# A change to a kernel

A Trainium2 kernel in raw Bass. Each change is traced through the code before it is run; then its result is given, and at the end why.

## The inputs

From the reference program:

~~~python
D_MODEL = 1024
BATCH = 1
SEQ = 512
DEPTH = 1
CHUNK = 64
Q_BLOCK = 128
SB_HEADS = 8
SB_HD = 64
SB_DIM = SB_HEADS * SB_HD
ML_HEADS = 4
ML_HD = 128
ML_DIM = ML_HEADS * ML_HD
CONV_W = 4
MEM_LEN = 256
MEM_HEADS = 4
MEM_HD = 128
MEM_DIM = MEM_HEADS * MEM_HD
N_BRANCH = 3
N_KEYS = 128
N_EXPERTS = N_KEYS * N_KEYS
PEER_HEADS = 8
PEER_QDIM = 256
PEER_HALF = PEER_QDIM // 2
PEER_TOPK = 16
PEER_BLOCK = 128
EPS = 1e-6
IN_COLS = 3 * SB_DIM + 3 * ML_DIM + 2 * ML_HEADS + ML_DIM + MEM_DIM + N_BRANCH * D_MODEL
kernel_name = "hybrid_stickbreak_mlstm_memxattn_peer"
_drawn_inputs = setup_inputs
def setup_inputs(seed: int = 0) -> dict:
    key = jax.random.key(seed)
    ks = jax.random.split(key, 26)
    def nrm(k, shape, scale):
        return jax.random.normal(k, shape, jnp.float32) * scale
    L = DEPTH
    return {
        "x": nrm(ks[0], (BATCH, SEQ, D_MODEL), 1.0),
        "mem": nrm(ks[1], (BATCH, MEM_LEN, D_MODEL), 1.0),
        "g_mix": 1.0 + nrm(ks[2], (L, D_MODEL), 0.1),
        "w_in": nrm(ks[3], (L, D_MODEL, IN_COLS), D_MODEL ** -0.5),
        "b_igate": nrm(ks[4], (L, ML_HEADS), 0.1),
        "b_fgate": 3.0 + nrm(ks[5], (L, ML_HEADS), 0.5),
        "conv_w": nrm(ks[6], (L, CONV_W, 2 * ML_DIM), 0.5),
        "conv_b": nrm(ks[7], (L, 2 * ML_DIM), 0.02),
        "ml_norm_g": 1.0 + nrm(ks[8], (L, ML_HD), 0.1),
        "mem_norm_g": 1.0 + nrm(ks[9], (L, D_MODEL), 0.1),
        "w_mem_kv": nrm(ks[10], (L, D_MODEL, 2 * MEM_DIM), D_MODEL ** -0.5),
        "q_norm_g": 1.0 + nrm(ks[11], (L, MEM_HD), 0.1),
        "k_norm_g": 1.0 + nrm(ks[12], (L, MEM_HD), 0.1),
        "w_sb_o": nrm(ks[13], (L, SB_DIM, D_MODEL), SB_DIM ** -0.5),
        "w_ml_o": nrm(ks[14], (L, ML_DIM, D_MODEL), ML_DIM ** -0.5),
        "w_mem_o": nrm(ks[15], (L, MEM_DIM, D_MODEL), MEM_DIM ** -0.5),
        "b_gate": nrm(ks[16], (L, N_BRANCH * D_MODEL), 0.1),
        "w_out": nrm(ks[17], (L, D_MODEL, D_MODEL), D_MODEL ** -0.5),
        "g_ffn": 1.0 + nrm(ks[18], (L, D_MODEL), 0.1),
        "w_peer_q": nrm(ks[19], (L, D_MODEL, PEER_HEADS * PEER_QDIM), D_MODEL ** -0.5),
        "peer_k1": nrm(ks[20], (L, PEER_HEADS, N_KEYS, PEER_HALF), PEER_HALF ** -0.5),
        "peer_k2": nrm(ks[21], (L, PEER_HEADS, N_KEYS, PEER_HALF), PEER_HALF ** -0.5),
        "peer_u": nrm(ks[22], (L, N_EXPERTS, D_MODEL), D_MODEL ** -0.5),
        "peer_v": nrm(ks[23], (L, N_EXPERTS, D_MODEL), 0.5),
    }
def setup_inputs(seed=0):
    import zlib
    import numpy as np
    out = dict(_drawn_inputs(seed))
    spreads = {}
    factors = {'b_igate': 64.0, 'conv_b': 3.348, 'q_norm_g': 3.16, 'k_norm_g': 3.259}
    for name, (base, spread) in spreads.items():
        noise = np.random.default_rng([zlib.crc32(name.encode()), seed]).standard_normal(out[name].shape)
        drawn = base * np.exp(spread * noise) if base else spread * noise
        out[name] = __import__('jax').numpy.asarray(drawn.astype(out[name].dtype))
    for name, factor in factors.items():
        out[name] = (out[name] * factor).astype(out[name].dtype)
    return out
~~~

## The kernel

This version passes the check below. Parts that the changes do not touch are left out, as marked.

~~~python
from contextlib import ExitStack
import concourse.bass as bass
import numpy as np
from concourse import mybir
F32 = mybir.dt.float32
F32R = mybir.dt.float32r
BF16 = mybir.dt.bfloat16
U32 = mybir.dt.uint32
ALU = mybir.AluOpType
ACT = mybir.ActivationFunctionType
AX = mybir.AxisListType
P = 128
T = 512
TT = T // P
D = 1024
KD = D // P
MEM = 256
MT = MEM // P
SBH, SBD = 8, 64
MLH = 4
NH = 4
HD = 128
BANK = 512
# ... lines 24 to 29 left out
NKEYS = 128
NEG = -3.0e38
GT = 8
PAIR = 2
# ... lines 34 to 40 stand in the diff
N_GATE = N_TOP + PER_BLOCK * (NBLK // 4)
PAIRS = SBH // 2
MASKED = -1.0e30
EARLY = (N_GATE + 8, N_GATE + 12, N_GATE + 16)
SPREAD = 128.0
KEEP = 1.0 - 1.0 / SPREAD
I_T, I_IF, I_N, I_KV, I_G, I_BR, I_OUT, I_PQ = 4, 20, 21, 37, 41, 65, 77, 85
NT = I_IF - I_T
ITEMS = 101
V_AT = (37, 39, 41, 43)
GATES_IN_KV = 4
# ... lines 52 to 66 stand in the diff
        return n - I_T + 1
    if n in V_AT:
        return 38 + V_AT.index(n)
# ... lines 70 to 75 stand in the diff
C_MIX, C_MEM, C_FFN, C_BGATE, C_CONVW, C_CONVB, C_MLG, C_QG, C_KG, NCOLS = 0, 8, 16, 24, 48, 80, 88, 89, 90, 91
def at_least(eng, sem, value):
    if isinstance(value, int) and value <= 0:
        return
    eng.wait_ge(sem, value)
def build(nc, A, out, gates_dram, pre_dram, acts_dram):
    ctx = ExitStack()
    with ctx:
        def sb(name, cols, dt=F32, rows=P):
            return ctx.enter_context(nc.sbuf_tensor(name, [rows, cols], dt))
        def sem(name):
            return ctx.enter_context(nc.semaphore(name))
# ... lines 88 to 92 left out
        cols = sb("cols", NCOLS)
        qg_scaled = sb("qg_scaled", 1)
        bif = sb("bif", 2, rows=4)
        sums = sb("sums", 64)
        roots = sb("roots", 64)
        rstd = sb("rstd", 64)
        key_cols = sb("key_cols", 32)
# ... lines 100 to 109 left out
        def carve_r(name, at, size):
            return carve(name, at, size, F32R)
# ... lines 112 to 116 left out
        projT = carve("projT", 22528, 8192)
        sb_v = carve("sb_v", 30720, 2048)
# ... lines 119 to 128 left out
        memT_r = carve_r("memT_r", 46096, 4096)
        tri_r = carve_r("tri_r", 50704, P)
        ones_r = carve_r("ones_r", 50832, P)
        mask = carve("mask", 50960, P)
        ident_bf = carve("ident_bf", 51088, P, BF16)
# ... lines 134 to 139 stand in the diff
        mem_k = carve("mem_k", 3072, 1024)
        mem_v = carve("mem_v", 4096, 1024)
        qk_squares = carve("qk_squares", 0, 3072)
        lk_hi = carve_r("lk_hi", 0, 2 * CAUSAL)
        lk_lo = carve_r("lk_lo", 45072, 2 * CAUSAL)
# ... lines 145 to 180 left out
        xs3 = xs.rearrange("p (t d) -> p t d", d=D)
        mems3 = mems.rearrange("p (t d) -> p t d", d=D)
        def parts(x, k, t):
            return x.rearrange("p (w k t) -> p w k t", w=2, k=k, t=t)
        xr4 = parts(xT_r, KD, T)
        mr4 = parts(memT_r, KD, MEM)
        gr4 = parts(merged_r, KD, T)
        hr4 = parts(hT_r, KD, T)
        h3 = h_res.rearrange("p (t d) -> p t d", d=D)
        hs3 = h_scaled.rearrange("p (t d) -> p t d", d=D)
# ... lines 191 to 199 stand in the diff
        ml_v4 = ml_v.rearrange("p (t h c) -> p t h c", t=TT, c=HD + 1)
        ml_o3 = ml_o.rearrange("p (t c) -> p t c", c=512)
        mem_q3 = mem_q.rearrange("p (t c) -> p t c", c=512)
        mem_k3 = mem_k.rearrange("p (t c) -> p t c", c=512)
        mem_v3 = mem_v.rearrange("p (t c) -> p t c", c=512)
        mem_qT3 = mem_qT.rearrange("p (h t) -> p h t", t=T)
        mem_kT3 = mem_kT.rearrange("p (h t) -> p h t", t=MEM)
# ... lines 207 to 221 left out
        S_X, S_Q, S_K, S_ML, S_H = 0, 6, 22, 30, 46
# ... lines 223 to 253 left out
        iota3 = iota_exp.bitcast(BF16).rearrange("p (k t) -> p k t", t=PAIR)
        ps = ctx.enter_context(nc.psum_tensor("ps", [P, 8 * BANK], F32))
        def bank(b, n=1):
            return ps[:, b * BANK:(b + n) * BANK]
# ... lines 258 to 272 stand in the diff
        squared, rooted = sem("squared"), sem("rooted")
        turned, xT_hi, xT_out, memT_hi, memT_out = (
            sem("turned"), sem("xT_hi"), sem("xT_out"), sem("memT_hi"), sem("memT_out"))
# ... lines 276 to 283 stand in the diff
        pre_out, sig_done, br_used, gated = sem("pre_out"), sem("sig_done"), sem("br_used"), sem("gated")
        pre_stored = [sem(f"pre_stored{s}") for s in range(2)]
        pre_back = [sem(f"pre_back{s}") for s in range(4)]
# ... lines 287 to 289 left out
        conv_done, silu_done, x_far = sem("conv_done"), sem("silu_done"), sem("x_far")
# ... lines 291 to 304 left out
        h_rooted, h_normed, hT_done, hT_hi, hT_out = (
            sem("h_rooted"), sem("h_normed"), sem("hT_done"), sem("hT_hi"), sem("hT_out"))
# ... lines 307 to 321 left out
        def wait_low_w(eng, n, made_by_dve=1):
            if isinstance(n, int):
                made_by_dve = sum(d < n for d in DVE_LOW)
            if isinstance(n, int) and n in DVE_LOW:
                eng.wait_ge(w_lo_dve, made_by_dve + 1)
            elif not isinstance(n, int) or n >= 0:
                eng.wait_ge(w_lo_ready, n + (1 - made_by_dve))
# ... lines 329 to 335 left out
        def _(pool):
# ... lines 337 to 351 left out
            def keep_causal(buf, done):
# ... lines 353 to 356 left out
                ins.then_inc(done, 1)
            def low_ws(base, count):
                def four(o, m):
                    for q in range(m):
                        n = base + q
                        pool.wait_ge(w_hi_ready, o * 4 + n)
                        pool.wait_ge(item_done, o * 4 + (n - 1))
                        pool.tensor_tensor(wr4[:, n % 2, 1, :], raw3[:, n % 4, :], wr4[:, n % 2, 0, :].bitcast(F32),
                                           ALU.subtract).then_inc(w_lo_ready, 1)
                if count >= 4:
                    with pool.Fori(0, count // 4) as o:
# ... lines 368 to 384 stand in the diff
            low_ws(I_G + GATES_IN_KV, 14)
            for h in range(MLH):
                pool.wait_ge(e_ready, h + 1)
                keep_causal(ew[h], e_masked)
            low_ws(I_G + 18, I_PQ - 1 - I_G - 18)
            pool.wait_ge(h_normed, TT)
            low_ws(I_PQ, ITEMS - I_PQ)
            pool.wait_ge(w_lo_ready, ITEMS - len(DVE_LOW))
            pool.iota(iota3, pattern=[[1, NKEYS], [0, PAIR]], base=0, channel_multiplier=0,
                      allow_small_or_imprecise_dtypes=True).then_inc(const_made, 1)
            for n in range(N_TOP):
                pool.wait_ge(u_hi, n + 1)
                pool.tensor_tensor(u2[n % 4][:, 1, :], u_raw[n % 4], u2[n % 4][:, 0, :].bitcast(F32),
                                   ALU.subtract).then_inc(u_lo, 1)
        @block.sync
        def _(sp):
            def load_x(i):
                sp.dma_start(xs3[:, i, :], A["x"][i * P:(i + 1) * P, :]).then_inc(x_in[i], 16)
            def load_item(n, s, skip=0, made_by_dve=1):
# ... lines 404 to 438 stand in the diff
            for m in range(24):
                while loaded <= gate_at(m) + 4:
                    load_item(loaded, loaded % 4)
# ... lines 442 to 446 left out
                if m == 20:
                    sp.wait_ge(s_ready, MLH)
                    sp.dma_start(xa3, A["x"].rearrange("(t p) d -> p t d", p=P)).then_inc(xa_in, 16)
# ... lines 450 to 473 left out
            sp.dma_start(keysT3, A["keysT"]).then_inc(keys_in, 16)
            load_items(I_PQ + 4, ITEMS, len(DVE_LOW))
            def load_u(n, s):
                if not isinstance(n, int) or n >= 4:
                    wait_low_u(sp, n - 4)
                sp.dma_start(u_raw[s], A["u"][n]).then_inc(u_in[s], 16)
            def load_v(n, s):
                at_least(sp, v_lo, n - 3)
                sp.dma_start(vr[:, s, :], A["v"][n]).then_inc(v_in[s], 16)
# ... lines 483 to 493 left out
            sp.wait_ge(item_done, I_OUT)
# ... lines 495 to 556 left out
            for h in range(2):
                c_ = slice(h * BANK, (h + 1) * BANK)
                sp.wait_ge(flushed, TT + h)
                sp.dma_start(out[(TT - 1) * P:TT * P, c_], h3[:, TT - 1, c_]).then_inc(stored, 16)
            sp.wait_ge(stored, 16 * (TT + 1))
        @block.tensor
        def _(pe):
            def turn(dst, src, rows_=P):
                return pe.transpose(dst, src, ident[0:rows_, 0:rows_])
            def take_item(n, made_by_dve=1):
# ... lines 567 to 600 stand in the diff
                high_ready(n)
                t_part(s, b, act, 0)
                take_item(n, made_by_dve)
                t_part(s, b, act, 1)
            def n_item(n, s, j, b0, act, tiles, made=(None, None)):
                for w in range(2):
# ... lines 607 to 610 left out
                    if made[w] is not None:
                        pe.wait_ge(made[w], j + 1)
# ... lines 613 to 617 left out
                    ins.then_inc((hi_used, item_done)[w], 1)
            pe.wait_ge(const_set, 3)
            for i in range(WARM_PRODUCTS):
                pe.matmul(bank(0)[:, 0:P], neg_ones[:, :], neg_ones[:, :], start=True, stop=True)
            pe.wait_ge(const_set, CONSTS)
            pe.wait_ge(const_made, 4)
            def turn_x(i, k):
# ... lines 625 to 675 stand in the diff
                    pe.wait_ge(k_out, MT)
                elif b == 1:
                    pe.wait_ge(proj_out, NT)
# ... lines 679 to 681 left out
                for j in range(4):
                    n = I_N + 4 * b + j
                    n_item(n, n % 2, j, 4 * (1 - b % 2), xr4, TT)
            pe.wait_ge(n_out, 3 * TT)
# ... lines 686 to 692 stand in the diff
            pe.wait_ge(n_out, 4 * TT + MT)
            pe.wait_ge(sb_consts, 5)
            def turn_rows():
                pe.wait_ge(thr_made, 1)
                pe.wait_ge(y_out, PAIRS - 1)
                for i, r in enumerate((r_a, r_m)):
# ... lines 699 to 711 left out
            def sb_scores(p):
# ... lines 713 to 717 left out
                for h in range(2):
                    for kt in range(TT):
                        ins = pe.matmul(causal(h, kt)[:, 0:P], ident_bf, mask_bf, start=False, stop=False,
                                        skip_group_check=True)
                ins.then_inc(z_ready, 1)
            def sb_suffix(h):
                for w, made in enumerate((keep_hi, keep_lo)):
                    pe.wait_ge(made, h + 1)
                    for kt in range(TT):
                        upto = TT if h < 2 else min(kt + 2, TT)
                        for k2 in range(kt, upto):
                            behind = rest_r if h >= 2 and kt else ones_r
                            ins = pe.matmul(causal(h % 2, kt, k2), tri_r if k2 == kt else behind,
                                            part(lkr[w][h % 2], k2), start=False, stop=w == 1 and k2 == upto - 1,
                                            skip_group_check=True)
# ... lines 733 to 876 left out
            out_part(2, 3, hi_used).then_inc(item_done, 1)
            out_part(3, 2).then_inc(out_tile, 1)
            out_part(3, 3, hi_used).then_inc(item_done, 1)
# ... lines 880 to 905 left out
            for k in range(KD):
                if k == 2:
                    pe.wait_ge(hT_out, 1)
                    for t in range(TT):
                        turn_block(t, KD - 1)
                pe.wait_ge(hT_hi, k + 1)
                ins = pe.matmul(bank(0), wr4[:, I_PQ % 2, 0, k * P:(k + 1) * P], hr4[:, 0, k, :], start=k == 0, stop=False)
# ... lines 913 to 933 stand in the diff
            def turn_lists(t):
                pe.wait_ge(list_ready, t + 1)
                at_least(pe, list_out, t)
                for n in range(3):
                    ins = turn(bank(2)[:, n * P:(n + 1) * P], lists[t % 2].out[:, n, :])
                ins.then_inc(list_turned, 1)
            def up(n, s, first=0, last=16):
# ... lines 941 to 964 left out
            pe.wait_ge(hT_out, KD)
# ... lines 966 to 1017 left out
        def _(act):
            steps = [0]
            def link(ins):
                steps[0] += 1
                ins.then_inc(act_step, 1)
                act.wait_ge(act_step, steps[0])
            act.wait_ge(const_set, CONSTS)
            act.activation(roots[:, 60:61], eps_col[:, :], ACT.Sqrt)
            act.wait_ge(const_made, 4)
            for dst, src in ((tri_r, neg_tri[:, :]), (ones_r, neg_ones[:, :]), (ident_bf, ident[:, :]), (mask_bf, mask)):
                act.activation(dst, src, ACT.Copy).then_inc(sb_consts, 1)
            def square_x(i):
                act.wait_ge(x_in[i], 16)
                link(act.activation(work[:, 0:D], xs3[:, i, :], ACT.Square, accum_out=sums[:, i:i + 1]))
# ... lines 1032 to 1092 stand in the diff
            high_w(I_N + 2, (I_N + 2) % 4)
            act.activation(r_abs, r_abs, ACT.Ln, bias=1.0).then_inc(if_ln, 1)
            for b in range(4):
                for j in range(4):
                    n = I_N + 4 * b + j + 2
                    if n > I_N + 2:
                        high_w(n, n % 4)
# ... lines 1100 to 1104 left out
            act.activation(roots[:, S_Q:S_ML], sums[:, S_Q:S_ML], ACT.Sqrt, bias=eps_col[:, :],
                           scale=1.0 / HD).then_inc(qk_rooted, 1)
# ... lines 1107 to 1118 left out
            def hi_part(h):
                act.wait_ge(keep_ready, h + 1)
                act.activation(lkr[0][h % 2], lk[h % 2], ACT.Copy).then_inc(keep_hi, 1)
# ... lines 1122 to 1129 left out
            for p in range(PAIRS):
# ... lines 1131 to 1138 left out
                if p == 0:
                    act.wait_ge(rows_made, 1)
                    act.activation(r_m, r_m, ACT.Exp, scale=-1.0).then_inc(thr_made, 1)
            for h in range(MLH):
                act.wait_ge(d_ready, h + 1)
                act.activation(ew[h], ew[h], ACT.Exp, scale=-1.0).then_inc(e_ready, 1)
# ... lines 1145 to 1154 left out
            act.activation(roots[:, S_ML:S_H], sums[:, S_ML:S_H], ACT.Sqrt, bias=eps_col[:, :],
                           scale=1.0 / HD).then_inc(ml_factors, 1)
# ... lines 1157 to 1171 left out
            for h in range(NH):
# ... lines 1173 to 1178 left out
                elif h == 2:
                    for q in range(MLH):
                        act.wait_ge(mlT_done, q + 1)
                        act.activation(yT[1][:, q, :], bank(q), ACT.Copy,
                                       scale=cols[:, C_MLG:C_MLG + 1]).then_inc(mlT_out, 1)
# ... lines 1184 to 1197 left out
            def merged_hi(q):
                act.wait_ge(gated, 10 + 2 * q)
                act.activation(merged_r[:, q * D:(q + 1) * D], mergedT[:, q * D:(q + 1) * D], ACT.Copy,
                               scale=1.0 / SPREAD).then_inc(m_hi, 1)
# ... lines 1202 to 1212 left out
            def square_h(b, t):
                c_ = S_H + 4 * (1 - b) + t
                act.wait_ge(h_out, b * TT + t + 1)
                return act.activation(junk[:, 0:BANK], h3[:, t, b * BANK:(b + 1) * BANK], ACT.Square,
                                      accum_out=sums[:, c_:c_ + 1])
# ... lines 1218 to 1226 left out
            def root_h(t):
                c_ = slice(S_H + t, S_H + t + 1)
                link(square_h(1, t))
                act.activation(roots[:, c_], sums[:, c_], ACT.Sqrt, bias=sums[:, S_H + 8 + t:S_H + 9 + t],
                               scale=1.0 / (D * SPREAD * SPREAD)).then_inc(h_rooted, 1)
            def scale_h(t):
                act.wait_ge(h_factors, t + 2)
                for b in range(2):
                    half = slice(b * BANK, (b + 1) * BANK)
                    act.activation(hs3[:, t, half], hs3[:, t, half], ACT.Copy,
                                   scale=rstd[:, S_H + t:S_H + t + 1]).then_inc(h_scaled_act, 1)
# ... lines 1238 to 1286 left out
            def gate_copy(g, i):
                act.wait_ge(gate_done, g + 1)
                act.activation(stage4[:, i // 4 % 2, :, (i % 4) * GT:(i % 4 + 1) * GT],
                               bank(2 + 2 * (i % 4 % 3), 2).rearrange("p (q k) -> p k q", k=NKEYS),
                               ACT.Copy).then_inc(gate_out, 1)
# ... lines 1292 to 1309 left out
            def prepare(n, s):
                act.wait_ge(v_in[s], (n - s) * 4 + 16 if isinstance(n, int) else n * 4 + (16 - 4 * s))
                at_least(act, down_done, n - 3)
                act.activation(v2[s][:, 0, :], vr[:, s, :], ACT.Copy, scale=KEEP).then_inc(v_hi, 1)
                act.wait_ge(w_full, n + 1)
                act.activation(w2[:, s, 0, :], wf[:, s % 2, :], ACT.Copy, scale=1.0 / SPREAD).then_inc(w_hi, 1)
# ... lines 1316 to 1329 left out
        def _(dve):
            steps = [0]
            def link(ins):
                steps[0] += 1
                ins.then_inc(dve_step, 1)
                dve.wait_ge(dve_step, steps[0])
            dve.wait_ge(const_made, 4)
            dve.tensor_tensor(rest_r, neg_ones[:, :], neg_tri[:, :], ALU.subtract).then_inc(sb_consts, 1)
            def low_w(n):
                dve.wait_ge(w_hi_ready, max(n, 1))
# ... lines 1340 to 1400 stand in the diff
            def square_keys():
                dve.wait_ge(k_out, MT)
                link(dve.tensor_tensor(qk_squares[:, 2048:3072], mem_k, mem_k, ALU.mult))
                dve.tensor_reduce(sums[:, S_K:S_ML], qk_squares[:, 2048:3072].rearrange("p (g c) -> p g c", c=HD), AX.X,
                                  ALU.add).then_inc(qk_squared, 1)
            dve.wait_ge(row_in, 16)
            link(dve.tensor_copy(rstd_b.rearrange("q (t p) -> q t p", p=P), rstd_p.rearrange("q (p t) -> q t p", p=P)))
            def conv(g):
                dve.wait_ge(proj_out, g + 1)
# ... lines 1410 to 1413 left out
                for k in range(3):
                    lag = 3 - k
                    ins = dve.scalar_tensor_tensor(out=y_[:, lag:T], in0=x_[:, 0:T - lag], scalar=w[k],
                                                   in1=y_[:, lag:T], op0=ALU.mult, op1=ALU.add)
                    if k < 2:
                        link(ins)
# ... lines 1420 to 1434 stand in the diff
            low_w(I_IF + 1)
            dve.wait_ge(item_done, I_N)
            dve.tensor_tensor(r_zero, bank(0)[32:32 + MLH, :], rstd_b[32:32 + MLH, :], ALU.mult).then_inc(if_rows, 1)
            dve.tensor_tensor(r_max, bank(0)[0:MLH, :], rstd_b[0:MLH, :], ALU.mult).then_inc(if_rows, 1)
            dve.wait_ge(if_ln, 1)
            link(dve.tensor_scalar(r_f, r_zero, bif[:, 1:2], 0.0, ALU.add, ALU.min))
# ... lines 1441 to 1446 left out
            dve.tensor_tensor(r_m, r_b, r_max, ALU.add).then_inc(rows_made, 1)
            natural = [sb_v3, None, ml_o3, mem_q3]
            for b in range(4):
                dve.wait_ge(item_done, I_N + 4 * b + 4)
# ... lines 1451 to 1463 left out
            def take_gate(m):
                dve.wait_ge(item_done, gate_at(m) + 1)
# ... lines 1466 to 1468 left out
            for m in range(3):
                take_gate(m)
                low_w(I_KV + 3 + 2 * m)
                if m == 0:
                    dve.wait_ge(n_out, 4 * TT)
                    link(dve.tensor_tensor(qk_squares[:, 0:2048], mem_q, mem_q, ALU.mult))
                    dve.tensor_reduce(sums[:, S_Q:S_K], qk_squares[:, 0:2048].rearrange("p (g c) -> p g c", c=HD), AX.X,
                                      ALU.add).then_inc(qk_squared, 1)
            dve.wait_ge(item_done, V_AT[3] + 1)
# ... lines 1478 to 1483 left out
            def norm_q():
# ... lines 1485 to 1487 left out
                dve.tensor_tensor(q_, q_, spread(rstd[:, S_Q:S_K], 16, HD), ALU.mult).then_inc(qk_normed, 1)
            def norm_k():
                k_ = mem_k.rearrange("p (g c) -> p g c", c=HD)
                dve.tensor_tensor(k_, k_, spread(rstd[:, S_K:S_ML], 8, HD), ALU.mult).then_inc(qk_normed, 1)
# ... lines 1492 to 1664 left out
            def add_x(b, t):
                c_ = slice(b * BANK, (b + 1) * BANK)
                dve.tensor_tensor(h3[:, t, c_], bank(4 * b + t), xa3[:, t, c_], ALU.add).then_inc(h_out, 1)
            def times_g(b, t):
                c_ = slice(b * BANK, (b + 1) * BANK)
                dve.wait_ge(h_out, b * TT + t + 1)
                dve.tensor_tensor(hs3[:, t, c_], h3[:, t, c_], g_line[:, c_], ALU.mult)
            def factor_h(t):
                c_ = slice(S_H + t, S_H + t + 1)
# ... lines 1674 to 1779 left out
            def take_lists(t):
                c_ = slice(t * P, (t + 1) * P)
# ... lines 1782 to 1868 left out
            for h in range(2):
                c_ = slice(h * BANK, (h + 1) * BANK)
# ... lines 1871 to 1873 left out
def layouts(I):
    def f(n):
        return np.asarray(I[n])
    def cols(v):
# ... lines 1878 to 1923 left out
~~~

## The check

Each version is built for the chip and then run in the instruction-level simulator with its race detector on. The run must end, and the outputs must be finite and agree with the reference within bounds. A version can fail by a data race, a semaphore race, a deadlock, NaN or inf, wrong values, a read of memory that it has not written, or a refusal by the build. The simulator fills memory that was never written with NaN and refuses most reads of bytes that still belong to an earlier tile. The race detector takes semaphore waits and drains, with what follows from them, as order. Queue order serves between TensorE's matmuls and transposes, except in the row-tile case below; on another engine it does not order a compute instruction's write after an earlier compute instruction's read, whatever the distance. It also counts as data races, when nothing orders them, two engines on one PSUM bank and 32-partition quadrant, reads included; two matmuls from different row tiles of one tiling mode into one bank and quadrant; and two Pool instructions in which different Q7 cores both read or both write the same 16 partitions, the cores being counted from each operand's start partition. A wait on an engine's compute instruction covers its earlier compute instructions. Most reads of SBUF or PSUM bytes last written under another tensor's name are refused, padding included.

## Change 1, to the kernel above

~~~diff
--- before.py
+++ after.py
@@ -34,7 +34,7 @@
 BLK = 32
 NBLK = T // BLK
 CH = 4
-WARM_PRODUCTS = 7
+WARM_PRODUCTS = 9
 NCH = NKEYS // CH
 RING, N_PRE = 0, NKEYS
 N_TOP, PER_BLOCK = 60, 12
@@ -52,15 +52,17 @@
 GATE_ASIDE = 5
 def gate_bank(m):
     return 6 if m == GATE_ASIDE else 7
-DVE_LOW = (0, I_IF + 1) + tuple(I_KV + d for d in (1, 3, 5, 7)) + (I_PQ - 1,)
+DVE_LOW = (I_IF + 1,) + tuple(I_KV + d for d in (1, 3, 5, 7)) + (I_PQ - 1,)
 MIX_LOW = len(DVE_LOW) - 1
 def gate_at(m):
     return I_KV + 1 + 2 * m if m < GATES_IN_KV else I_G + m
+T_AT = (0, 1, 2, 3, 5, 7, 9) + tuple(range(11, 20))
+K_AT = (4, 6, 8, 10)
 def weights_of(n):
-    if n < I_T:
-        return 34 + n
+    if n in K_AT:
+        return 34 + K_AT.index(n)
     if n < I_IF:
-        return (n - I_T + 8) % NT
+        return (T_AT.index(n) + 8) % NT
     if n == I_IF:
         return n - I_T
     if n < I_KV:
@@ -70,6 +72,7 @@
     return 42 + (n - I_KV - 1) // 2 if n < I_G + GATES_IN_KV else n + 1
 SCORES_AFTER = {1: (0,), 3: (1, 2), 5: (3, 4), 7: (5, 6), 9: (7, 8), 11: (9, 10), 13: (11, 12), 14: (13,), 15: (14,)}
 CONV_AFTER = {4: 0, 7: 1, 10: 2, 13: 3}
+SILU_BEHIND = {10: 0, 15: 1, 18: 2, 21: 3}
 SILU_AFTER = {(2, 0): 4, (2, 1): 5, (3, 0): 6, (3, 2): 7}
 EXP_AFTER, TURN_AFTER = (12, 24, 36, 49), (22, 35, 47, 56)
 SCORE_SLOTS = 8
@@ -134,6 +137,7 @@
         mask_bf = carve("mask_bf", 51152, P, BF16)
         rest_r = carve_r("rest_r", 51216, P)
         rstd_b = carve("rstd_b", 51344, T)
+        w_y = carve_r("w_y", 36880, 4096)
         rstd_p = carve("rstd_p", 31744, T)
         mem_qT = carve("mem_qT", 0, 2048)
         mem_kT = carve("mem_kT", 2048, 1024)
@@ -191,9 +195,11 @@
         xa3 = x_again.rearrange("p (t d) -> p t d", d=D)
         raw3 = w_raw.rearrange("p (s c) -> p s c", c=D)
         wr4 = w_r.rearrange("p (s w c) -> p s w c", s=2, w=2)
+        wy4 = w_y.rearrange("p (s w c) -> p s w c", s=2, w=2)
         projT3 = projT.rearrange("p (g t) -> p g t", t=T)
         mergedT3 = mergedT.rearrange("p (g t) -> p g t", t=T)
         x_scaled = projT3[:, 0:4, :]
+        mem_scaled = projT[:, 0:2048].rearrange("p (k t) -> p k t", t=MEM)
         qryT3 = qryT.rearrange("p (g t) -> p g t", t=T)
         keysT3 = keysT.rearrange("p (g k) -> p g k", k=NKEYS)
         sb_v3 = sb_v.rearrange("p (t c) -> p t c", c=512)
@@ -258,15 +264,19 @@
         def block_bank(k):
             return bank(k + 1 if k < KD - 1 else 1)
         def x_bank(k):
-            return bank(k if k < 6 else k - 4)
+            return bank(k if k < 6 else k - 6)
+        def t_bank(j):
+            return 6 + j if j < 2 else j % 4
         def query_bank(n):
             return (0, 2, 1, 3)[n % 4]
+        def slot_of(n):
+            return wy4[:, n - 2] if isinstance(n, int) and 2 <= n < 4 else wr4[:, n % 2]
         def mem_part(k):
-            return bank(k // 2)[:, k % 2 * MEM:(k % 2 + 1) * MEM]
+            return bank(4 + k // 2 % 2)[:, k % 2 * MEM:(k % 2 + 1) * MEM]
         const_set, const_made = sem("const_set"), sem("const_made")
         row_out, row_in, if_in = sem("row_out"), sem("row_in"), sem("if_in")
         if_rows = sem("if_rows")
-        hi_used, low_made = sem("hi_used"), sem("low_made")
+        hi_used = sem("hi_used")
         params_in, keys_in, xa_in = sem("params_in"), sem("keys_in"), sem("xa_in")
         x_in = [sem(f"x_in{i}") for i in range(TT)]
         mem_in, k_out = [sem(f"mem_in{i}") for i in range(MT)], sem("k_out")
@@ -276,8 +286,8 @@
         act_step, dve_step = sem("act_step"), sem("dve_step")
         w_in = [sem(f"w_in{s}") for s in range(4)]
         w_hi_ready, w_lo_ready, item_done = sem("w_hi_ready"), sem("w_lo_ready"), sem("item_done")
-        w_lo_dve, w_pool = sem("w_lo_dve"), sem("w_pool")
-        w_half, w_one_hi = sem("w_half"), sem("w_one_hi")
+        w_lo_dve = sem("w_lo_dve")
+        w_one_hi, mem_far = sem("w_one_hi"), sem("mem_far")
         rstd_made = sem("rstd_made")
         h_scaled_act, h_factors = sem("h_scaled_act"), sem("h_factors")
         proj_out, n_out, pq_out, h_out, out_tile = sem("proj_out"), sem("n_out"), sem("pq_out"), sem("h_out"), sem("out_tile")
@@ -368,17 +378,23 @@
                         four(o, 4)
                 if count % 4:
                     four(count // 4, count % 4)
-            for i, done in enumerate((w_pool, w_hi_ready)):
-                c_ = slice(i * BANK, (i + 1) * BANK)
-                pool.wait_ge((w_half, w_in[0])[i], 16)
-                pool.tensor_scalar(wr4[:, 0, 0, c_], raw3[:, 0, c_], KEEP, 1.0, ALU.mult, ALU.mult).then_inc(done, 1)
+            def low_one(n):
+                pool.tensor_tensor(slot_of(n)[:, 1, :], raw3[:, n % 4, :], slot_of(n)[:, 0, :].bitcast(F32),
+                                   ALU.subtract).then_inc(w_lo_ready, 1)
+            pool.wait_ge(w_hi_ready, 1)
+            low_one(0)
             pool.wait_ge(w_one_hi, 1)
-            for i, done in enumerate((w_pool, w_lo_ready)):
-                c_ = slice(i * BANK, (i + 1) * BANK)
-                pool.tensor_tensor(wr4[:, 1, 1, c_], raw3[:, 1, c_], wr4[:, 1, 0, c_].bitcast(F32),
-                                   ALU.subtract).then_inc(done, 1)
-            pool.wait_ge(low_made, KD)
-            low_ws(2, I_IF - 1)
+            low_one(1)
+            for k in range(KD):
+                pool.wait_ge(xT_hi, k + 1)
+                at_least(pool, xT_out, k - 3)
+                pool.tensor_scalar(x_scaled[:, k % 4, :], xr4[:, 0, k, :].bitcast(F32), SPREAD - 1.0, 1.0,
+                                   ALU.mult, ALU.mult).then_inc(x_far, 1)
+            for n in range(2, 6):
+                pool.wait_ge(w_hi_ready, n)
+                at_least(pool, item_done, n - 3)
+                low_one(n)
+            low_ws(6, I_IF - 5)
             low_ws(I_IF + 2, I_KV - 1 - I_IF)
             for n in V_AT[1:]:
                 low_ws(n, 1)
@@ -404,35 +420,31 @@
                 wait_low_w(sp, n - 4, made_by_dve)
                 w = weights_of(n) if isinstance(n, int) else n + skip
                 sp.dma_start(raw3[:, s, :], A["w"][w]).then_inc(w_in[s], 16)
+            load_item(0, 0)
+            sp.dma_start(cols[:, :], A["cols"]).then_inc(params_in, 16)
+            load_item(1, 1)
+            for i in range(TT):
+                load_x(i)
+            load_item(2, 2)
+            load_item(3, 3)
             for i in range(MT):
                 sp.dma_start(mems3[:, i, :], A["mem"][i * P:(i + 1) * P, :]).then_inc(mem_in[i], 16)
-            sp.dma_start(cols[:, :], A["cols"]).then_inc(params_in, 16)
-            for i in range(2):
-                c_ = slice(i * BANK, (i + 1) * BANK)
-                sp.dma_start(raw3[:, 0, c_], A["w"][weights_of(0)][:, c_]).then_inc((w_half, w_in[0])[i], 16)
-            load_item(1, 1)
-            load_x(0)
-            load_item(2, 2)
-            load_x(1)
-            load_x(2)
-            load_x(3)
-            load_item(3, 3)
             sp.dma_start(bif[:, :], A["bif"]).then_inc(if_in, 16)
             sp.dma_start(wf_raw.rearrange("p (k c) -> p k c", c=MLH),
                          A["w"][weights_of(I_IF) + 1].rearrange("p (k c) -> p k c", c=P)[:, :, 0:MLH]).then_inc(if_in, 16)
-            for n in range(4, 8):
-                load_item(n, n % 4)
+            load_item(4, 0)
+            load_item(5, 1)
             sp.wait_ge(rstd_made, 1)
             sp.dma_start(acts_dram[1, 0, :].rearrange("(p t) -> p t", p=P), rstd[:, 0:TT]).then_inc(row_out, 16)
             sp.wait_ge(row_out, 16)
             sp.dma_start(rstd_p, acts_dram[1, 0, :].partition_broadcast(P)).then_inc(row_in, 16)
             sp.dma_start(acts_dram[2, 0:2, :].rearrange("a b -> (a b)").rearrange("(p k) -> p k", k=KD),
                          cols[:, C_FFN:C_FFN + KD]).then_inc(row_out, 16)
-            for n in range(8, I_IF + 8):
+            for n in range(6, I_IF + 8):
                 load_item(n, n % 4)
             with sp.Fori((I_IF + 8) // 4, (I_KV - 1) // 4) as i:
                 for s in range(4):
-                    load_item(i * 4 + s, s, 1 - I_T, 2)
+                    load_item(i * 4 + s, s, 1 - I_T, 1)
             sp.wait_ge(rows_made, 1)
             sp.dma_start(acts_dram[0, 0:4, :], r_max).then_inc(row_out, 16)
             loaded = I_KV - 1
@@ -567,34 +579,11 @@
                 wait_low_w(pe, n, made_by_dve)
             def high_ready(n):
                 pe.wait_ge(w_hi_ready, n)
-            def key_high(j):
-                pe.wait_ge(*((w_pool, 1), (w_one_hi, 1), (w_hi_ready, 2), (w_hi_ready, 3))[j])
-                for k in range(2):
-                    if j == 0 and k == 1:
-                        pe.wait_ge(w_hi_ready, 1)
-                    pe.wait_ge(memT_hi, 2 * j + k + 1)
-                    for t in range(MT):
-                        ins = pe.matmul(bank(6 + t), mr4[:, 0, 2 * j + k, t * P:(t + 1) * P],
-                                        wr4[:, j % 2, 0, k * BANK:(k + 1) * BANK], start=j + k == 0, stop=False,
-                                        skip_group_check=True)
-                ins.then_inc(hi_used, 1)
-            def key_low(j):
-                if j == 1:
-                    pe.wait_ge(w_pool, 2)
-                for k in range(2):
-                    if k == (j == 1):
-                        take_item(j)
-                    pe.wait_ge(memT_out, 2 * j + k + 1)
-                    for t in range(MT):
-                        ins = pe.matmul(bank(6 + t), mr4[:, 1, 2 * j + k, t * P:(t + 1) * P],
-                                        wr4[:, j % 2, 1, k * BANK:(k + 1) * BANK], start=False, stop=j == 3 and k == 1,
-                                        skip_group_check=True)
-                ins.then_inc(item_done, 1)
             def t_part(s, b, act, w, made=None):
                 for k in range(KD):
                     if made is not None:
                         pe.wait_ge(made, k + 1)
-                    ins = pe.matmul(bank(b), wr4[:, s, w, k * P:(k + 1) * P], act[:, w, k, :],
+                    ins = pe.matmul(bank(b), slot_of(s)[:, w, k * P:(k + 1) * P], act[:, w, k, :],
                                     start=k + w == 0, stop=k == KD - 1 and w == 1)
                 ins.then_inc((hi_used, item_done)[w], 1)
             def t_item(n, s, b, act, made_by_dve=1):
@@ -625,51 +614,72 @@
                 ins = turn(x_bank(k)[:, i * P:(i + 1) * P], xs3[:, i, k * P:(k + 1) * P])
                 if i == TT - 1:
                     ins.then_inc(turned, 1)
-            for i in range(MT):
-                pe.wait_ge(mem_in[i], 16)
-                for k in range(KD):
-                    ins = turn(mem_part(k)[:, i * P:(i + 1) * P], mems3[:, i, k * P:(k + 1) * P])
-                    if i == MT - 1:
-                        ins.then_inc(turned, 1)
-            for j in range(2):
-                key_high(j)
-                key_low(j)
             for i in range(TT):
-                if i == 2:
-                    key_high(2)
                 pe.wait_ge(x_in[i], 16)
-                for k in range(KD - 2) if i else (4, 5, 0, 1, 2, 3):
-                    if i == 0 and k < 4:
-                        pe.wait_ge(low_made, 2 * k + 2)
+                for k in range(KD - 2):
                     turn_x(i, k)
-            key_low(2)
-            key_high(3)
-            key_low(3)
-            high_ready(I_T)
-            pe.wait_ge(low_made, KD + 1)
+            def first_part(j, w, k):
+                ins = pe.matmul(bank(t_bank(j)), wr4[:, j, w, k * P:(k + 1) * P], xr4[:, w, k, :],
+                                start=k + w == 0, stop=k == KD - 1 and w == 1, skip_group_check=True)
+                if k == KD - 1:
+                    ins.then_inc((hi_used, item_done)[w], 1)
+            def turn_mem(first):
+                for i in range(MT):
+                    pe.wait_ge(mem_in[i], 16)
+                    for k in range(first, first + 4):
+                        ins = turn(mem_part(k)[:, i * P:(i + 1) * P], mems3[:, i, k * P:(k + 1) * P])
+                        if i == MT - 1:
+                            ins.then_inc(turned, 1)
+            def key_item(q):
+                n = K_AT[q]
+                for w in range(2):
+                    if w:
+                        take_item(n)
+                    else:
+                        high_ready(n)
+                    pe.wait_ge((memT_hi, memT_out)[w], 2 * q + 2)
+                    for k in range(2):
+                        for t in range(MT):
+                            ins = pe.matmul(bank(6 + t), mr4[:, w, 2 * q + k, t * P:(t + 1) * P],
+                                            wr4[:, n % 2, w, k * BANK:(k + 1) * BANK], start=q + k + w == 0,
+                                            stop=q == 3 and k + w == 2, skip_group_check=True)
+                    ins.then_inc((hi_used, item_done)[w], 1)
+            high_ready(1)
+            pe.wait_ge(w_one_hi, 1)
             for k in range(KD):
+                if 2 <= k < 4:
+                    pe.wait_ge(xT_out, k - 1)
+                    for i in range(TT):
+                        turn_x(i, 4 + k)
+                pe.wait_ge(xT_hi, k + 1)
+                for j in range(2):
+                    first_part(j, 0, k)
                 if k == 2:
-                    for late in (6, 7):
-                        pe.wait_ge(low_made, KD + late - 3)
-                        for i in range(TT):
-                            turn_x(i, late)
-                pe.wait_ge(xT_hi, k + 1)
-                ins = pe.matmul(bank(0), wr4[:, I_T % 2, 0, k * P:(k + 1) * P], xr4[:, 0, k, :], start=k == 0, stop=False)
-            ins.then_inc(hi_used, 1)
-            high_ready(I_T + 1)
-            t_part((I_T + 1) % 2, 1, xr4, 0)
-            take_item(I_T)
-            t_part(I_T % 2, 0, xr4, 1, made=xT_out)
-            take_item(I_T + 1)
-            t_part((I_T + 1) % 2, 1, xr4, 1)
-            for n in range(2, 4):
-                t_item(I_T + n, n % 2, n, xr4)
-            with pe.Fori(1, NT // 4) as i:
-                for s in range(4):
-                    pe.wait_ge(proj_out, i * 4 + (s - 3))
-                    t_item(i * 4 + (I_T + s), s % 2, s, xr4)
+                    take_item(0)
+                    take_item(1)
+                if k >= 2:
+                    pe.wait_ge(xT_out, k - 1)
+                    for j in range(2):
+                        first_part(j, 1, k - 2)
+            for k in range(KD - 2, KD):
+                pe.wait_ge(xT_out, k + 1)
+                for j in range(2):
+                    first_part(j, 1, k)
+            turn_mem(0)
+            for n in range(2, I_IF):
+                if n in K_AT:
+                    if n == K_AT[0]:
+                        pe.wait_ge(memT_out, 4)
+                        turn_mem(4)
+                        pe.wait_ge(proj_out, 2)
+                    key_item(K_AT.index(n))
+                else:
+                    j = T_AT.index(n)
+                    if j >= 6:
+                        pe.wait_ge(proj_out, j - 3)
+                    t_item(n, n, t_bank(j), xr4)
             pe.wait_ge(proj_out, NT - 3)
-            t_item(I_IF, I_IF % 2, 0, xr4)
+            t_item(I_IF, I_IF, 0, xr4)
             for b in range(4):
                 if b == 0:
                     pe.wait_ge(xT_out, KD)
@@ -686,7 +696,7 @@
             def gate_item(m):
                 at_least(pe, pre_out, m - (m == GATE_ASIDE))
                 n = gate_at(m)
-                t_item(n, n % 2, gate_bank(m), xr4)
+                t_item(n, n, gate_bank(m), xr4)
             for j in range(4):
                 n_item(V_AT[j], V_AT[j] % 2, j, 4, mr4, MT)
                 gate_item(j)
@@ -913,21 +923,21 @@
             ins.then_inc(hi_used, 1)
             high_ready(I_PQ + 1)
             pe.wait_ge(hT_out, 2)
-            t_part((I_PQ + 1) % 2, query_bank(1), hr4, 0)
+            t_part(I_PQ + 1, query_bank(1), hr4, 0)
             take_item(I_PQ)
-            t_part(I_PQ % 2, 0, hr4, 1, made=hT_out)
+            t_part(I_PQ, 0, hr4, 1, made=hT_out)
             take_item(I_PQ + 1)
-            t_part((I_PQ + 1) % 2, query_bank(1), hr4, 1)
+            t_part(I_PQ + 1, query_bank(1), hr4, 1)
             for n in range(1, 4):
                 if n > 1:
-                    t_item(I_PQ + n, (I_PQ + n) % 2, query_bank(n), hr4)
+                    t_item(I_PQ + n, I_PQ + n, query_bank(n), hr4)
                 else:
                     pe.wait_ge(keys_in, 16)
                 for g in SCORES_AFTER.get(n, ()):
                     key_scores(g, g)
             for n in range(4, 16):
                 pe.wait_ge(pq_out, n - 3)
-                t_item(I_PQ + n, (I_PQ + n) % 2, query_bank(n), hr4)
+                t_item(I_PQ + n, I_PQ + n, query_bank(n), hr4)
                 for g in SCORES_AFTER.get(n, ()):
                     key_scores(g, g % 4)
             key_scores(15, 3)
@@ -1032,61 +1042,60 @@
             def square_mem(i):
                 act.wait_ge(mem_in[i], 16)
                 link(act.activation(work[:, 0:D], mems3[:, i, :], ACT.Square, accum_out=sums[:, TT + i:TT + i + 1]))
-            square_mem(0)
-            def high_w(n, q):
+            def high_w(n, q, back=2):
                 act.wait_ge(w_in[q], (n // 4 + 1) * 16 if isinstance(n, int) else n * 4 + (16 - 4 * q))
-                at_least(act, hi_used, n - 1)
-                if n >= 2:
-                    wait_low_w(act, n - 2)
-                act.activation(wr4[:, q % 2, 0, :], raw3[:, q, :], ACT.Copy, scale=KEEP).then_inc(w_hi_ready, 1)
+                at_least(act, hi_used, n + 1 - back)
+                if n >= back:
+                    wait_low_w(act, n - back)
+                act.activation(slot_of(n)[:, 0, :], raw3[:, q, :], ACT.Copy, scale=KEEP).then_inc(w_hi_ready, 1)
+            high_w(0, 0)
+            act.wait_ge(w_in[1], 16)
+            act.activation(wr4[:, 1, 0, :], raw3[:, 1, :], ACT.Copy, scale=KEEP).then_inc(w_one_hi, 1)
+            for i in range(TT - 1):
+                square_x(i)
             act.wait_ge(params_in, 16)
             for k in range(KD):
-                if k == 6:
-                    act.wait_ge(w_in[1], 16)
-                    act.activation(wr4[:, 1, 0, :], raw3[:, 1, :], ACT.Copy, scale=KEEP).then_inc(w_one_hi, 1)
-                act.wait_ge(turned, k // 2 * 2 + 2)
-                act.activation(mr4[:, 0, k, :], mem_part(k), ACT.Copy,
-                               scale=cols[:, C_MEM + k:C_MEM + k + 1]).then_inc(memT_hi, 1)
-            high_w(2, 2)
-            square_x(0)
-            square_x(1)
-            square_x(3)
-            high_w(3, 3)
-            def scaled_x(k):
-                act.wait_ge(xT_hi, k + 1)
-                act.activation(x_scaled[:, k % 4, :], xr4[:, 0, k, :].bitcast(F32), ACT.Copy,
-                               scale=SPREAD - 1.0).then_inc(x_far, 1)
-            for k in range(KD):
-                if k in (3, 6):
-                    n = I_T + k // 6
-                    high_w(n, n % 4)
-                act.wait_ge(turned, KD + k + 1)
+                act.wait_ge(turned, k + 1)
                 act.activation(xr4[:, 0, k, :], x_bank(k), ACT.Copy,
                                scale=cols[:, C_MIX + k:C_MIX + k + 1]).then_inc(xT_hi, 1)
                 if k == 2:
                     act.wait_ge(squared, 1)
                     act.activation(roots[:, 0:TT], sums[:, 0:TT], ACT.Sqrt, bias=eps_col[:, :],
                                    scale=1.0 / D).then_inc(rooted, 1)
-                if k in (5, 6):
-                    scaled_x(k - 1)
-            scaled_x(6)
-            scaled_x(7)
-            square_mem(1)
+            high_w(2, 2, back=4)
+            high_w(3, 3, back=4)
+            for i in range(MT):
+                square_mem(i)
             act.activation(roots[:, TT:S_Q], sums[:, TT:S_Q], ACT.Sqrt, bias=eps_col[:, :],
                            scale=1.0 / D).then_inc(rooted, 1)
+            def mem_high(k):
+                act.wait_ge(turned, KD + k // 2 * 2 + 2)
+                act.activation(mr4[:, 0, k, :], mem_part(k), ACT.Copy,
+                               scale=cols[:, C_MEM + k:C_MEM + k + 1]).then_inc(memT_hi, 1)
+                act.wait_ge(memT_hi, k + 1)
+                act.activation(mem_scaled[:, k, :], mr4[:, 0, k, :].bitcast(F32), ACT.Copy,
+                               scale=SPREAD - 1.0).then_inc(mem_far, 1)
+            high_w(4, 0, back=4)
+            act.wait_ge(xT_out, KD)
+            for k in range(4):
+                mem_high(k)
+            high_w(5, 1, back=4)
+            for k in range(4, KD):
+                mem_high(k)
+                if k == 5:
+                    high_w(6, 2)
             def silu(g):
                 act.wait_ge(conv_done, g + 1)
                 act.activation(projT3[:, 8 + g, :], conv_out[:, g % 2, :], ACT.Silu).then_inc(silu_done, 1)
-            for n in range(I_T + 2, I_IF + 3):
+            for n in range(7, I_IF + 3):
                 if n == I_IF:
                     act.wait_ge(if_in, 32)
                     act.wait_ge(w_in[I_IF % 4], (I_IF // 4 + 1) * 16)
                     link(act.activation(raw3[:, I_IF % 4, :].rearrange("p (k c) -> p k c", c=P)[:, :, 32:32 + MLH],
                                         wf_raw.rearrange("p (k c) -> p k c", c=MLH), ACT.Copy))
                 high_w(n, n % 4)
-                g = CONV_AFTER.get(n - I_T - 4)
-                if g is not None:
-                    silu(g)
+                if n in SILU_BEHIND:
+                    silu(SILU_BEHIND[n])
             act.wait_ge(if_rows, 1)
             link(act.activation(r_abs, r_zero, ACT.Abs, bias=bif[:, 1:2]))
             link(act.activation(r_abs, r_abs, ACT.Exp, scale=-1.0))
@@ -1340,61 +1349,29 @@
                 at_least(dve, item_done, n - 1)
                 dve.tensor_tensor(wr4[:, n % 2, 1, :], raw3[:, n % 4, :], wr4[:, n % 2, 0, :].bitcast(F32),
                                   ALU.subtract).then_inc(w_lo_dve, 1)
-            def mem_low(k):
-                dve.wait_ge(memT_hi, k // 2 * 2 + 2)
-                dve.scalar_tensor_tensor(out=mr4[:, 1, k, :], in0=mem_part(k), scalar=cols[:, C_MEM + k:C_MEM + k + 1],
-                                         in1=mr4[:, 0, k, :].bitcast(F32), op0=ALU.mult,
-                                         op1=ALU.subtract).then_inc(low_made, 1)
-            def mem_two(k):
-                dve.wait_ge(low_made, k + 1)
-                dve.scalar_tensor_tensor(out=mr4[:, 1, k, :], in0=mr4[:, 1, k, :].bitcast(F32), scalar=SPREAD,
-                                         in1=mr4[:, 0, k, :].bitcast(F32), op0=ALU.mult, op1=ALU.add).then_inc(memT_out, 1)
             dve.wait_ge(params_in, 16)
             dve.tensor_scalar(qg_scaled[:, :], cols[:, C_QG:C_QG + 1], HD_SCALE, None, ALU.mult)
-            link(dve.tensor_scalar(key_cols[:, 0:KD], cols[:, C_MIX:C_MIX + KD], SPREAD, None, ALU.mult))
-            mem_low(0)
-            mem_low(1)
-            dve.wait_ge(w_pool, 1)
-            dve.tensor_tensor(wr4[:, 0, 1, 0:BANK], raw3[:, 0, 0:BANK], wr4[:, 0, 0, 0:BANK].bitcast(F32), ALU.subtract)
-            dve.wait_ge(w_hi_ready, 1)
-            dve.tensor_tensor(wr4[:, 0, 1, BANK:D], raw3[:, 0, BANK:D], wr4[:, 0, 0, BANK:D].bitcast(F32),
-                              ALU.subtract).then_inc(w_lo_dve, 1)
-            mem_two(0)
-            for k in range(2, 6):
-                mem_low(k)
-                mem_two(k - 1)
-            mem_low(6)
-            mem_low(7)
-            for k in range(5, KD):
-                mem_two(k)
-            dve.wait_ge(x_in[2], 16)
-            dve.scalar_tensor_tensor(out=sb_v[:, 0:D], in0=xs3[:, 2, :], scalar=1.0, in1=xs3[:, 2, :], op0=ALU.mult,
-                                     op1=ALU.mult, accum_out=sums[:, 2:3]).then_inc(squared, 1)
+            link(dve.tensor_scalar(key_cols[:, 0:2 * KD], cols[:, C_MIX:C_MIX + 2 * KD], SPREAD, None, ALU.mult))
+            dve.wait_ge(x_in[TT - 1], 16)
+            dve.scalar_tensor_tensor(out=sb_v[:, 0:D], in0=xs3[:, TT - 1, :], scalar=1.0, in1=xs3[:, TT - 1, :],
+                                     op0=ALU.mult, op1=ALU.mult, accum_out=sums[:, TT - 1:TT]).then_inc(squared, 1)
             def x_low(k):
-                dve.wait_ge(xT_hi, k + 1)
-                dve.scalar_tensor_tensor(out=xr4[:, 1, k, :], in0=x_bank(k), scalar=cols[:, C_MIX + k:C_MIX + k + 1],
-                                         in1=xr4[:, 0, k, :].bitcast(F32), op0=ALU.mult,
-                                         op1=ALU.subtract).then_inc(low_made, 1)
-            def x_two(k):
-                dve.wait_ge(low_made, KD + k + 1)
-                dve.scalar_tensor_tensor(out=xr4[:, 1, k, :], in0=xr4[:, 1, k, :].bitcast(F32), scalar=SPREAD,
-                                         in1=xr4[:, 0, k, :].bitcast(F32), op0=ALU.mult, op1=ALU.add).then_inc(xT_out, 1)
-            def x_far_low(k):
-                dve.wait_ge(x_far, k - 3)
+                dve.wait_ge(x_far, k + 1)
                 dve.scalar_tensor_tensor(out=xr4[:, 1, k, :], in0=x_bank(k), scalar=key_cols[:, k:k + 1],
                                          in1=x_scaled[:, k % 4, :], op0=ALU.mult, op1=ALU.subtract).then_inc(xT_out, 1)
-            for k in range(4):
+            def mem_low(k):
+                dve.wait_ge(mem_far, k + 1)
+                dve.scalar_tensor_tensor(out=mr4[:, 1, k, :], in0=mem_part(k), scalar=key_cols[:, KD + k:KD + k + 1],
+                                         in1=mem_scaled[:, k, :], op0=ALU.mult, op1=ALU.subtract).then_inc(memT_out, 1)
+            for k in range(KD):
                 x_low(k)
-            dve.wait_ge(rooted, 1)
-            dve.reciprocal(rstd[:, 0:TT], roots[:, 0:TT]).then_inc(rstd_made, 1)
-            for k in range(4):
-                x_two(k)
-            for k in range(4, KD):
-                x_far_low(k)
+                if k == 3:
+                    dve.wait_ge(rooted, 1)
+                    dve.reciprocal(rstd[:, 0:TT], roots[:, 0:TT]).then_inc(rstd_made, 1)
             def take_keys():
                 dve.wait_ge(rooted, 2)
                 link(dve.reciprocal(rstd[:, TT:S_Q], roots[:, TT:S_Q]))
-                dve.wait_ge(item_done, I_T)
+                dve.wait_ge(item_done, K_AT[3] + 1)
                 for t in range(MT):
                     dve.tensor_scalar(mem_k3[:, t, :], bank(6 + t), rstd[:, TT + t:TT + t + 1], None,
                                       ALU.mult).then_inc(k_out, 1)
@@ -1420,15 +1397,18 @@
                 ins.then_inc(conv_done, 1)
             for j in range(NT):
                 g = (j + 8) % NT
-                dve.wait_ge(item_done, I_T + j + 1)
+                dve.wait_ge(item_done, T_AT[j] + 1)
                 if g < 4:
                     dve.scalar_tensor_tensor(out=projT3[:, g, :], in0=bank(j % 4), scalar=SBD ** -0.5, in1=rstd_b,
                                              op0=ALU.mult, op1=ALU.mult).then_inc(proj_out, 1)
                 else:
                     dve.tensor_tensor(projT3[:, g, :], bank(j % 4), rstd_b, ALU.mult).then_inc(proj_out, 1)
-                if j == 2:
+                if j in (1, 3):
+                    for k in range(2 * j - 2, 2 * j + 2):
+                        mem_low(k)
+                if j == 6:
                     take_keys()
-                if j == 5:
+                if j == 8:
                     square_keys()
                 if j in CONV_AFTER:
                     conv(CONV_AFTER[j])
~~~

### Trace

1. The hunks in order:
 - Constants: `WARM_PRODUCTS` becomes 9. Item 0 leaves `DVE_LOW`. `T_AT` and `K_AT` interleave projection and key items. `SILU_BEHIND` is new.
 - Memory: `w_y` is carved at 36880, size 4096. `mem_scaled` lies over projT columns 0:2048.
 - Banks: `x_bank(6)` and `x_bank(7)` become 0 and 1. `t_bank` gives 6, 7, then j%4. `mem_part` uses banks 4 and 5.
 - Semaphores: `low_made`, `w_pool` and `w_half` go, and `mem_far` comes.
 - Pool: makes lows 0..5 singly and writes `x_scaled`.
 - SP: new load order. In the Fori the last argument of `load_item` becomes 1.
 - PE: items 0 and 1 are shared over k, then a python loop runs items 2..19.
 - PE, gates and queries: `t_item(n, n, ...)` selects through `slot_of`.
 - ACT: new order of highs, squares, `mem_high` and silu.
 - DVE: `x_low` and `mem_low` in one instruction each. The projection loop waits on `T_AT`.

2. Weight indices. `T_AT` is 0,1,2,3,5,7,9,11..19, which has 4+3+9=16 entries, equal to NT. `K_AT` is 4,6,8,10, with weights 34..37. Together they cover 0..19 once each.

3. Counts of highs and lows. Is `w_hi_ready` off by one? `high_w(0, 0)` gives 1, item 1 goes to `w_one_hi`, and `high_w(2, ...)` gives 2, so item n gives n. Pool waits 1 for item 0 and n for 2..5, which matches. `low_ws(6, I_IF - 5)` is 15 items, 6..20. Item 21 is DVE's, and Pool resumes at 22. For SP's Fori, one DVE low lies below items 24 and up, so the last argument 1 is correct.

4. Weight slots. Items 0,1 use wr4, 2,3 use wy4, 4,5 use wr4. `high_w(4, 0, back=4)` waits hi_used>=1 and low 0, so item 0's high has been read by PE and by Pool. Pool's low 4 waits item_done>=1, and low 5 waits 2. Item 6 uses back=2, hi_used>=5, covering item 4. Closed. The owners of columns 36880..40976 stand mostly in left-out lines, so that overlap stays undecided.

5. x turns. Before k=2 PE waits xT_out>=1 and writes x 6 into bank 0. Before k=3 it waits xT_out>=2 and writes x 7 into bank 1. ACT's read of bank 0 raises xT_hi, Pool waits on that and raises x_far, and DVE waits on that before reading. xT_out therefore covers all three. Pool's reuse of `x_scaled` waits `at_least(pool, xT_out, k - 3)`: k=4 waits 1, k=7 waits 4. Closed.

6. Does the ACT, PE, DVE and Pool loop stand still? ACT at k=2 waits squared>=1, which DVE gives after x_in[3] and params. PE at k=2 needs xT_out 1, which needs xT_hi 1 and x_far 1, both already possible. Lows 0 and 1 come before Pool's k loop. ACT at k=6 needs turned 7, issued by PE before its own wait on xT_hi 3. The loop advances to k=7 and xT_out 8.

7. Memory turns. `turn_mem(0)` fills banks 4 and 5 after PE waited xT_out 8, so x 4 and x 5 have been consumed. turned reaches 12, and `mem_high(0..3)` needs 10,10,12,12. DVE makes low 0..3 after j=1. PE waits `pe.wait_ge(memT_out, 4)` and refills. `mem_high(4..7)` needs 14,14,16,16. ACT's `high_w(6, 2)` at k=5 needs hi_used 5, the high of item 4, which needs memT_hi 2 and proj_out 2. DVE's j=0 and j=1 need item_done 1 and 2 and row_in, all earlier. SP's loads 4 and 5 need lows 0 and 1 only. No cycle.

8. `mem_scaled` against `x_scaled` and projT. ACT waits `act.wait_ge(xT_out, KD)` before writing it. DVE writes projT group 0 at j=8, after `take_keys` waited item_done>=11. PE's item 10 waited memT_out 8, so the reads by `mem_low` lie before that write through semaphores, not queue order. Closed.

9. Key banks. Item 4 writes banks 6 and 7, where j=0 and j=1 also went. PE waits `pe.wait_ge(proj_out, 2)` first, meant to cover DVE's evacuation of them. Which banks does DVE in fact read?

10. PE's `first_part` writes `bank(t_bank(j))`: j=0 bank 6, j=1 bank 7. DVE's loop, for j=0, has g=8 and takes the else arm: `dve.tensor_tensor(projT3[:, g, :], bank(j % 4), rstd_b, ALU.mult)`. That is bank 0. For j=1, g=9, it reads bank 1. The in0 operand was not moved to `t_bank(j)`. For j=2, t_bank is 2 and DVE reads 2. For j=15 both are 3. Only the first two differ.

11. What do banks 0 and 1 hold then? Their last writers are `turn_x(i, 6)` and `turn_x(i, 7)`. The next writers are item 5 (j=4, bank 0) and item 7 (j=5, bank 1). Both come after PE's proj_out>=2 wait. Item 2 and item 3 go to banks 2 and 3, and the memory turns to 4 and 5. So DVE's misplaced reads come after all earlier writes (item_done>=1 covers PE's turns) and before later ones. ACT's reads of these banks are ordered through xT_hi and x_far. No race, no bank conflict, no unwritten bytes: all four 128-column parts are written, and the values are finite.

12. Effect. Groups 8 and 9 of projT receive raw transposed x blocks 6 and 7 times rstd, not the projections of items 0 and 1. The real products in banks 6 and 7 are overwritten by key item 0 with start set on its first matmuls. Groups 8.. feed `silu` through the convolution into the mLSTM branch, so two groups are unrelated numbers.

13. Remaining places. `take_keys` at j=6 waits item_done 11, and items 9 and 10 need at most proj_out 3, so no cycle. From j>=6 the wait is proj_out>=j-3, reusing bank j%4 after j-4 was read; j=4 and j=5 reuse banks 0 and 1 after proj_out 2. Conv 0 follows j=4, and silu 0 is behind high 10, whose hi_used 9 does not need silu. `key_cols` has 32 columns and 16 are used. The new Pool instructions touch SBUF only.

14. Ranking. The mismatch between `t_bank(j)` in PE and `bank(j % 4)` in DVE is certain on every schedule and yields finite, wrong activations. The printed waits show no earlier race or cycle. The unseen owners of the `w_y` bytes are the only other risk. The forecast is wrong values at comparison with the reference.

Verdict before the run: it gives wrong values (chance of passing: 3 in 100).

### Result

The version failed with a data race.

~~~text
PsumBankConflict: PSUM bank conflict (core 0): DVE READ(ps) and the earlier Activation READ(ps) both use PSUM bank 4, partitions 0-31, and nothing orders them: the earlier instruction is Activation instruction #28 and engine DVE is only synchronized with Activation instructions through #27.
Prior Instruction I-7064 : ACT Activation wait:S[turned]>=10 out=[dt.float32r@memT_r_set+256:[[4096, 128], [1, 256]]] in=[dt.float32@ps_set+2304:[[4096, 128], [1, 256]], 0, dt.float32@cols_set+9:[[91, 128], [1, 1]], 0] func=ActivationFunctionType.Copy  update:S[memT_hi]++1
Current Instruction I-8789 : DVE TensorScalarPtr wait:S[mem_far]>=1 out=[dt.float32r@memT_r_set+2048:[[4096, 128], [1, 256]]] in=[dt.float32@ps_set+2048:[[4096, 128], [1, 256]], dt.float32@key_cols_set+8:[[32, 128], [1, 1]], dt.float32@projT_set:[[8192, 128], [1, 256]]] op0=AluOpType.mult reverse0=False op1=AluOpType.subtract reverse1=False apply_transpose=False is_tensor_scalar_addr=False is_scalar_tensor_tensor=True is_tensor_tensor_scan=False negate_second_output=False  update:S[memT_out]++1
~~~

## Trying a fix

DVE and ACT read PSUM bank 4 with no order between them. ACT's input offset 2304 is 4 * 512 + 256 and its scale is column 9, so it is `mem_high(1)` waiting for turned 10. DVE's offset 2048 with `key_cols` column 8 is `mem_low(0)`. `mem_part` puts blocks 2i and 2i+1 in one bank, yet the new `mem_low` waits only for `mem_far` k + 1. Count 1 follows ACT's #27, the far write of block 0, and leaves #28 free. The removed `mem_low` waited for the whole pair. The repair must cover ACT's reads of both blocks: `mem_far` k // 2 * 2 + 2 does, and pairs 2, 4 and 6 had the same gap. Separately, steps 9 to 12 found DVE reading `bank(j % 4)` where PE filled `bank(t_bank(j))`; that operand is mended too.

~~~diff
--- before.py
+++ after.py
@@ -1361,5 +1361,5 @@
                                          in1=x_scaled[:, k % 4, :], op0=ALU.mult, op1=ALU.subtract).then_inc(xT_out, 1)
             def mem_low(k):
-                dve.wait_ge(mem_far, k + 1)
+                dve.wait_ge(mem_far, k // 2 * 2 + 2)
                 dve.scalar_tensor_tensor(out=mr4[:, 1, k, :], in0=mem_part(k), scalar=key_cols[:, KD + k:KD + k + 1],
                                          in1=mem_scaled[:, k, :], op0=ALU.mult, op1=ALU.subtract).then_inc(memT_out, 1)
@@ -1403,5 +1403,5 @@
                                              op0=ALU.mult, op1=ALU.mult).then_inc(proj_out, 1)
                 else:
-                    dve.tensor_tensor(projT3[:, g, :], bank(j % 4), rstd_b, ALU.mult).then_inc(proj_out, 1)
+                    dve.tensor_tensor(projT3[:, g, :], bank(t_bank(j)), rstd_b, ALU.mult).then_inc(proj_out, 1)
                 if j in (1, 3):
                     for k in range(2 * j - 2, 2 * j + 2):
~~~

Each `mem_far` wait now lies behind both ACT reads of the bank, and ACT's next reads there follow `memT_out` 4 through PE's refill. Counts 2, 4, 6 and 8 all arrive: ACT makes a pair without needing DVE's low of it, so no cycle appears. `bank(t_bank(j))` gives banks 6 and 7 for j = 0 and 1, which key item 0 rewrites only after `proj_out` 2. The hidden owners of the `w_y` bytes and later users of the memory rows are the remaining risk. Chance of passing: 68 in 100.

The patched version passed the check.

The pass confirms that waiting for the pair on `mem_far` removes the bank conflict, and the patched version was not run on a chip. The patch cures the fault. It gives up the overlap of an even block's low with ACT's work on the odd one, slightly more than needed: a wait on `memT_hi` for the pair beside `mem_far` k + 1 would leave out the odd block's far write. The operand `bank(t_bank(j))` was never tested alone, so its fault rests on the code.

## Why change 1 failed

The deciding rule comes from the check and the PSUM page: two engines must not be on one bank and quadrant at once, reads and disjoint columns included. Before the change DVE's wait for both high copies of a pair kept its reads behind ACT's.

The second fault has its own rule: a reader must name the bank that the producer filled. A semaphore count orders the two but does not choose the bank.

A chip is exposed too. The Trainium skill's PSUM page measured ScalarE and VectorE reads overlapping on one bank and quadrant as `PSUM_COLLISION` with wrong data. Whether these two would overlap in time was not run.

The trace in hindsight. Step 7 left the fault out. It said "DVE makes low 0..3 after j=1", which holds, and used the `turned`, `memT_out` and `proj_out` counts of the memory blocks only to look for a cycle. It never examined DVE's wait on `mem_far`, although step 1 had already noted that `mem_part` uses banks 4 and 5. Listing ACT's next instruction after the first `mem_far` would have shown the pair.

Step 14's "The printed waits show no earlier race or cycle" is therefore false, and so is its claim that the unseen owners of the `w_y` bytes are the only other risk.

Steps 10 to 12 found a real second fault by the code. The run stopped before any comparison of values, so the wrong values they predict were not shown by a run. The patched version reads `bank(t_bank(j))` in the arm that takes j = 0 and 1.

To carry over. When a handoff between two engines changes and blocks share a PSUM bank, check what the signalling engine accesses next after each signal. Every access of one engine to a bank and quadrant must be ordered before or after each access of the other to it, even in other columns; here ACT's read of the odd block had to come before DVE's read of the even one, or after it.
